# Two-layer modulated transformer with latent attention and index-selected sparse attention

A Trainium2 kernel in raw Bass, and a series of changes to it. Each change is traced through the code, then its result is given.

A prelude block computes the first modulation vectors, the bias tables and the inverse root for the first normalisation, and `nc.Fori(0, DEPTH)` then runs two layers. In the prelude the sixteen `ada` tiles are split between the vector engine, which multiplies and reduces, and gpsimd, whose products the scalar engine sums. In a layer, the sync engine streams weight tiles through a four-slot `ring`, and the tensor engine projects most of them into three rotating PSUM banks `pj` in the order of `bank_jobs`. The scalar and vector engines drain the banks and, with gpsimd, carry out the gates, the normalisations and the attention steps, with the `fillers` placed between steps by `fill_places`. Within a block, every order between engines is set by hand with semaphores: `s_w` for loads, `s_full` and `s_free` for banks, and chains such as `s_pre` for dependent work on one engine.

## The inputs

The reference program's inputs, by name, type and shape:

~~~text
x_prompt: float32 [1, 512, 1024]
x_sample: float32 [1, 32, 1024]
c_prompt: float32 [1, 1024]
c_sample: float32 [1, 1024]
cache_ckv: float32 [2, 1, 512, 256]
cache_krope: float32 [2, 1, 512, 32]
cache_kb: float32 [2, 1, 512, 2, 64]
cache_vb: float32 [2, 1, 512, 2, 64]
cache_kidx: float32 [2, 1, 512, 64]
w_ada: float32 [2, 1024, 3072]
b_ada: float32 [2, 3072]
g_norm: float32 [2, 1024]
w_in: float32 [2, 1024, 5096]
g_qnorm: float32 [2, 384]
w_uq: float32 [2, 384, 768]
g_kvnorm: float32 [2, 256]
w_ukv: float32 [2, 256, 1024]
w_oa: float32 [2, 512, 1024]
w_ob: float32 [2, 512, 1024]
w_out: float32 [2, 1024, 1024]
rel_bias: float32 [32, 8]
g_final: float32 [1024]
~~~

## The kernel

This version passes the check below. Parts that the changes do not touch are left out, as marked.

~~~python
from contextlib import ExitStack
import numpy as np
import concourse.bass as bass
from concourse import mybir
from concourse.alu_op_type import AluOpType as ALU
F32 = mybir.dt.float32
BF16 = mybir.dt.bfloat16
ACT = mybir.ActivationFunctionType
AX = mybir.AxisListType
P = 128
D = 1024
TP, TS = 512, 32
NT = TP + TS
HF = NT // 2
PAST = 512
DEPTH = 2
KD = D // P
NH = 8
NOPE, ROPE, VD = 64, 32, 64
QL, KVL = 384, 256
HD = 64
NBK = 32
EPS = 1e-6
MLA_SCALE = float((NOPE + ROPE) ** -0.5)
DSA_SCALE = float(HD ** -0.5)
IDX_SCALE = float((NH ** -0.5) * (HD ** -0.5))
TOPK_P, TOPK_S = TP // 4, (PAST + TS) // 4
CHUNK = 64
MASKED = 1e30
UNSEEN = -3.0e38
TAKEN = -3.4e38
CUT = -3.2e38
NQ = TP // P
DOFF, ND = 543, 672
EARLY_GB = 2
FIRST_DSA = 2 + NH * NQ
ADA_STEP = 6
RING = 4
SLOT = 8 * 136
O_CQ, O_CKV, O_KR, O_GA, O_QB, O_KB, O_VB, O_QI, O_KI, O_WI, O_GB, O_MA, O_MB = (
    0, 384, 640, 672, 1184, 1696, 1824, 1952, 2464, 2528, 2536, 3048, 4072)
def weight_tiles():
    t = [("kx", 0, P, 1024)] + [("qi", n, P, 1024) for n in range(4)] + [("vw", 0, P, 1088)]
    t += [("ga", n, P, 1024) for n in range(4)] + [("ckv", n, P, 1024) for n in range(2)]
    t += [("cq", n, P, 1024) for n in range(3)] + [("gb", n, P, 1024) for n in range(EARLY_GB)]
    t += [("uk", 0, P, 1024), ("uv", 0, P, 1024)] + [("uq", n, P, 768) for n in range(4)]
    t += [("ukt", n, 64, 1024) for n in range(2)]
    first = {("uvs", 0): 3}
    for s, jobs in fill_places().items():
        for k, n, _ in jobs:
            first.setdefault((k, n), s)
    for n in range(24):
        first["ada", n] = ADA_STEP + 2 * n
    t += [(k, n, P, 1024) for k, n in sorted(first, key=first.get)]
    t += [("wo", n, P, 1024) for n in range(8)] + [("wx", n, P, 1024) for n in range(8)]
    return t
def stored_tiles():
    return sorted(weight_tiles(), key=lambda tile: tile[0] != "ada")
def fill_places():
    places, jobs = {}, fillers()
    dense = len(jobs) - 32
    for i, j in enumerate(jobs):
        places.setdefault(FIRST_DSA + i - dense if i >= dense else i * (FIRST_DSA - 2) // (dense - 1), []).append(j)
    return places
def fillers():
    f = [("gb", t, b) for t in range(EARLY_GB, 4) for b in range(2)]
    f += [("qb", t, b) for t in range(4) for b in range(2)] + [("kb", 0, b) for b in range(2)]
    f += [("ma", t, b) for t in range(8) for b in range(2)]
    f += [("mb", t, b) for t in range(8) for b in range(2)]
    return f
def bank_jobs():
    j = [("kx", 0, b) for b in range(2)] + [("qi", t, b) for t in range(4) for b in range(2)]
    j += [("vw", t, 0) for t in range(5)]
    for k, n in (("ga", 4), ("ckv", 2), ("cq", 3), ("gb", EARLY_GB)):
        j += [(k, t, b) for t in range(n) for b in range(2)]
    j += [("uk", t, 0) for t in range(4)] + [("uv", t, 0) for t in range(4)]
    j += [("uqn", t, b) for t in range(4) for b in range(2)]
    j += [(k, r, b) for r in range(2) for b in range(2) for k in ("uqa", "uqb")]
    j += fillers()
    for f in range(8):
        j += [(k, f, b) for b in range(2) for k in ("ya", "yb")]
    j += [("wx", f, b) for f in range(8) for b in range(2)]
    return j
def attention_steps():
    s = [("ms", m, 0) for m in range(2)]
    s += [("mp", h, i) for h in range(NH) for i in range(NQ)]
    s += [("dp", h, i) for h in range(NH) for i in range(NQ)]
    s += [("ds", g, 0) for g in range(2)]
    return s
def reverse(ap, start, stop):
    dims = [list(d) for d in ap.ap]
    step, n = dims[-1]
    dims[-1] = [-step, stop - start]
    return bass.AP(tensor=ap.tensor, offset=ap.offset + step * (n - 1 - start), ap=dims)
def half(b):
    return slice(b * HF, (b + 1) * HF)
def build(nc, A):
    tiles = weight_tiles()
    slot_of = {(k, n): i % RING for i, (k, n, _, _) in enumerate(tiles)}
    load_no = {(k, n): i // RING + 1 for i, (k, n, _, _) in enumerate(tiles)}
    jobs = bank_jobs()
    job_no = {j: i for i, j in enumerate(jobs)}
    steps = attention_steps()
    NS = len(steps)
    fill_at = fill_places()
    off, offs = 0, {}
    for k, n, p, w in stored_tiles():
        offs[k, n] = off
        off += p * w
    with ExitStack() as ctx:
        def sb(name, shape, dt=F32):
            return ctx.enter_context(nc.sbuf_tensor(name, shape, dt))
        def sem(name):
            return ctx.enter_context(nc.semaphore(name))
        xT = sb("xT", [P, KD, NT])
        hT = sb("hT", [P, KD, NT])
# ... lines 117 to 121 left out
        gate_a = sb("gate_a", [P, 4, NT])
        gate_b = sb("gate_b", [P, 4, NT])
        wide = sb("wide", [P, 4352 + 4096 + 2048])
        q_mla = wide[:, 0:4352].rearrange("p (h t) -> p h t", h=NH)
# ... lines 126 to 186 left out
        pj = [ctx.enter_context(nc.psum_tensor(f"pj{b}", [P, 512], F32)) for b in range(3)]
        ps = ctx.enter_context(nc.psum_tensor("ps", [P, 2, 512], F32))
        turned = ctx.enter_context(nc.psum_tensor("turned", [P, 2, 512], F32))
        pt = [turned[:, b, :] for b in range(2)]
        po = ctx.enter_context(nc.psum_tensor("po", [P, 512], F32))
        def w(kind, n):
            return ring[:, slot_of[kind, n], :]
        def w8(kind, n):
            return w(kind, n)[:, 0:1024].rearrange("p (k c) -> p k c", k=8)
        scratch = nc.dram_tensor("bias_rows", [NH, ND], F32, kind="Internal").ap()
        def modulation(dve, link):
            for g in range(2):
                last = dve.scalar_tensor_tensor(out=mod[:, 0:16, g], in0=mod[:, 0:16, g], scalar=0.5,
                                                in1=b_ada[:, 0:16], op0=ALU.mult, op1=ALU.add)
            link(last)
            for g in range(2):
                last = dve.scalar_tensor_tensor(out=amp[:, :, g], in0=mod[:, 8:16, g], scalar=1.0, in1=g_x[:, :],
                                                op0=ALU.add, op1=ALU.mult)
            link(last)
        s_c = sem("c_loaded")
        s_bias_in = sem("bias_inputs_loaded")
# ... lines 208 to 215 left out
        s_silu = sem("c_silu")
        s_prod = sem("ada_products")
        s_sum = sem("ada_sums")
        s_sq = sem("first_squared")
        s_st = sem("first_summed")
        s_rt = sem("first_root")
        s_pre = sem("prelude_vector")
        ada_pair = [wide[:, 2048 * g:2048 * g + 2048].rearrange("p (a k) -> p a k", a=2) for g in range(5)]
        ada_pair += [ring[:, 2 * g:2 * g + 2, 0:D] for g in range(2)]
        ada_pair += [gate_a.rearrange("p a t -> p (a t)")[:, 0:2 * D].rearrange("p (a k) -> p a k", a=2)]
        pool_tiles = (2, 6, 10)
        summed = ck_s.rearrange("p a t -> p (a t)")[:, 0:D]
        prod = gate_b.rearrange("p a t -> p (a t)")[:, 0:2 * D].rearrange("p (a k) -> p a k", a=2)
        with nc.Block() as block:
            onehot = hT[0:NBK, 6:8, :].rearrange("p a t -> p (a t)")[:, 0:ND]
            masks_f = hT[:, 0, 0:3 * P].rearrange("p (a c) -> p a c", a=3)
            repeat_f = hT[0:TS, 1, 0:P]
            th = hT[:, 2:6, :].rearrange("p a t -> p (a t)")[:, 0:2 * D].rearrange("p (g k) -> p g k", g=2)
            @block.sync
            def _(sp):
                sp.dma_start(silu_c[:, :, :], bass.AP(tensor=A["c"].tensor, offset=0, ap=[[0, P], [D, 2], [1, D]])
                             ).then_inc(s_c, 16)
                for dst, src in ((relb[:, :], A["relb"]), (onehot, A["onehot"])):
                    sp.dma_start(dst, src).then_inc(s_bias_in, 16)
                for g in range(8):
                    o = offs["ada", 2 * g]
                    sp.dma_start(ada_pair[g], A["wts"][DEPTH - 1, o:o + 2 * P * D].rearrange("(a p k) -> p a k", a=2, p=P)
                                 ).then_inc(s_first[g], 16)
                    if g == 1:
                        for dst, src in ((ones[:, :], A["ones"]), (xT[:, :, :], A["xT"])):
                            sp.dma_start(dst, src).then_inc(s_x, 16)
                for dst, src in ((b_ada[:, :], A["b_ada"][DEPTH - 1]), (g_x[:, :], A["g_x"][DEPTH - 1]),
                                 (masks_f, A["masks"]), (repeat_f, A["repeat"]),
                                 (ident[:, :], A["ident"]), (rope_cos[:, :], A["cos"]), (rope_sin[:, :], A["sin"]),
                                 (g_fin[:, :], A["g_fin"])):
                    sp.dma_start(dst, src).then_inc(s_const, 16)
                sp.wait_ge(s_bsb, 1)
                sp.dma_start(scratch, tmp[0:NH, :, :].rearrange("p a t -> p (a t)")[:, 0:ND]).then_inc(s_bout, 16)
                sp.wait_ge(s_bout, 16)
                for h in range(NH):
                    sp.dma_start(bias_p[:, h, :], bass.AP(
                        tensor=scratch.tensor, offset=h * ND + DOFF - 384 - (P - 1), ap=[[1, P], [1, TP]])).then_inc(s_btab, 16)
                for h in range(NH):
                    r, g = h % 4, h // 4
                    sp.dma_start(bias_s[TS * r:TS * r + TS, g, :], bass.AP(
                        tensor=scratch.tensor, offset=h * ND + DOFF - PAST - (TS - 1), ap=[[1, TS], [1, NT]])).then_inc(s_btab, 16)
            @block.tensor
            def _(pe):
                pe.wait_ge(s_bias_in, 32)
                for b in range(2):
                    last = pe.matmul(pt[b][0:NH, 0:ND // 2], relb[:, :], onehot[:, b * ND // 2:(b + 1) * ND // 2],
                                     start=True, stop=True)
                last.then_inc(s_brow, 1)
                for k in range(KD):
                    pe.wait_ge(s_sq, k + 1)
                    for b in range(2):
                        last = pe.matmul(ps[:, b, 0:HF], ones[:, :], squares[:, k % 3, half(b)],
                                         start=(k == 0), stop=(k == KD - 1))
                    last.then_inc(s_st, 1)
            @block.scalar
            def _(act):
                act.wait_ge(s_c, 16)
                act.activation(th, silu_c[:, :, :], ACT.Tanh, scale=0.5).then_inc(s_tanh, 1)
                act.wait_ge(s_brow, 1)
                act.activation(tmp[0:NH, :, :].rearrange("p a t -> p (a t)")[:, 0:ND].rearrange("p (b n) -> p b n", b=2),
                               turned[0:NH, :, 0:ND // 2], ACT.Copy).then_inc(s_bsb, 1)
                act.wait_ge(s_x, 32)
                def tile_sums(n):
                    act.wait_ge(s_prod, n + 1)
                    for g in range(2):
                        act.activation(qb.rearrange("p a t -> p (a t)")[:, 0:D], prod[:, g, :], ACT.Copy,
                                       accum_out=mod[:, pool_tiles[n], g:g + 1]).then_inc(s_sum, 1)
                        act.wait_ge(s_sum, 2 * n + g + 1)
                for k in range(KD):
                    if k % 4 == 0:
                        tile_sums(k // 4)
                    if k >= 3:
                        act.wait_ge(s_st, k - 2)
                    act.activation(squares[:, k % 3, :], xT[:, k, :], ACT.Square).then_inc(s_sq, 1)
                act.wait_ge(s_st, KD)
                act.wait_ge(s_pre, 1)
                act.activation(rstd[0].rearrange("p (b t) -> p b t", b=2), ps[:, :, 0:HF], ACT.Sqrt,
                               bias=eps[:, :], scale=1.0 / D).then_inc(s_rt, 1)
                tile_sums(2)
            @block.gpsimd
            def _(pool):
                pool.wait_ge(s_silu, 1)
                for n, t in enumerate(pool_tiles):
                    pool.wait_ge(s_first[t // 2], 16)
                    if n:
                        pool.wait_ge(s_sum, 2 * n)
                    for g in range(2):
                        last = pool.tensor_tensor(prod[:, g, :], ada_pair[t // 2][:, t % 2, :], silu_c[:, g, :], ALU.mult)
                    last.then_inc(s_prod, 1)
            @block.vector
            def _(dve):
                chain = [0]
                def link(ins):
                    chain[0] += 1
                    ins.then_inc(s_pre, 1)
                    dve.wait_ge(s_pre, chain[0])
                link(dve.memset(eps[:, :], EPS))
                dve.wait_ge(s_tanh, 1)
                dve.scalar_tensor_tensor(out=silu_c[:, :, :], in0=th, scalar=1.0, in1=silu_c[:, :, :],
                                         op0=ALU.add, op1=ALU.mult).then_inc(s_silu, 1)
                dve.wait_ge(s_silu, 1)
                for t in range(16):
                    if t in pool_tiles:
                        continue
                    if t == 15:
                        dve.wait_ge(s_rt, 1)
                        link(dve.reciprocal(rstd[0], rstd[0]))
                    dve.wait_ge(s_first[t // 2], 16)
                    for g in range(2):
                        link(dve.tensor_tensor_reduce(summed, ada_pair[t // 2][:, t % 2, :], silu_c[:, g, :],
                                                      1.0, 0.0, ALU.mult, ALU.add, mod[:, t, g:g + 1]))
                dve.wait_ge(s_const, 128)
                dve.tensor_copy(masks[:, :, :], masks_f)
                dve.tensor_copy(repeat[:, :], repeat_f)
                dve.wait_ge(s_sum, 2 * len(pool_tiles))
                modulation(dve, link)
        s_w = [sem(f"weights_loaded{r}") for r in range(RING)]
        s_par = sem("layer_vectors_loaded")
        s_cache = sem("cache_loaded")
        s_ada = sem("ada_tile_done")
        s_xsq = sem("x_squared")
        s_xst = sem("x_squares_summed")
        s_xrt = sem("x_root_taken")
        s_xin = sem("x_scaled")
# ... lines 345 to 349 left out
        s_kxc = sem("key_copies_ready")
        s_kr8 = sem("rotary_keys_spread")
        s_wi = sem("index_weights_ready")
        s_isc = sem("index_scores_ready")
# ... lines 354 to 357 left out
        s_gad = sem("gate_one_added")
        s_gat = sem("gates_ready")
        s_lat = sem("latents_copied")
        s_lsq = sem("latents_squared")
# ... lines 362 to 395 left out
        def index_banks(n):
            return (ps, turned)[n % 2]
        def index_bank(n):
            return (ps, turned)[n % 4 // 2][:, n % 2, :]
        sample_step = [k in ("ms", "ds") for k, _, _ in steps]
        def both_banks(s):
            return sample_step[s] or (s > 0 and sample_step[s - 1])
# ... lines 403 to 424 left out
        with nc.Fori(0, DEPTH) as layer:
            with nc.Block() as block:
                @block.sync
                def _(sp):
                    for dst, src in ((b_ada, A["b_ada"]), (g_x, A["g_x"]), (g_q, A["g_q"]), (g_kv, A["g_kv"])):
                        sp.dma_start(dst[:, :], src[layer]).then_inc(s_par, 16)
                    for n, (kind, t, p, width) in enumerate(tiles):
                        if n >= RING:
                            sp.wait_ge(*used_up[tiles[n - RING][0:2]])
                        o = offs[kind, t]
                        sp.dma_start(ring[0:p, n % RING, 0:width],
                                     A["wts"][layer, o:o + p * width].rearrange("(p w) -> p w", p=p)
                                     ).then_inc(s_w[n % RING], 16)
                        if n == 3:
                            for dst, src in ((ck_s[:, :, 0:PAST], A["ckT"]), (cv_s[:, 0:4, :], A["ckv"]),
                                             (kr_s[64:96, 0:PAST], A["krT"]), (kb_s[:, 0:PAST], A["kbT"]),
                                             (vb_s[:, 0:4, :], A["vb"]), (ki_s[0:64, 0:PAST], A["kiT"]),
                                             (ki_s[64:128, 0:PAST], A["kiT"])):
                                sp.dma_start(dst, src[layer]).then_inc(s_cache, 16)
                    sp.wait_ge(s_lno, 1)
                    sp.dma_start(A["o_ckv"][layer], ckv[:, :, :]).then_inc(s_out, 16)
                    sp.wait_ge(s_kx, 2)
                    sp.dma_start(A["o_kr"][layer], kr[64:96, :]).then_inc(s_out, 16)
                    sp.wait_ge(s_wi, 5)
                    sp.dma_start(A["o_vbp"][layer], vb[:, :, :]).then_inc(s_out, 16)
                    sp.dma_start(A["o_vbs"][layer], vb_s[0:TS, 4, :]).then_inc(s_out, 16)
                    sp.wait_ge(s_qkb, 10)
                    sp.dma_start(A["o_kb"][layer], kb[:, :]).then_inc(s_out, 16)
                    sp.wait_ge(s_out, 16 * 6)
                @block.tensor
                def _(pe):
                    def loaded(kind, n):
                        pe.wait_ge(s_w[slot_of[kind, n]], 16 * load_no[kind, n])
                    def bank(job):
                        i = job_no[job]
                        if i >= 3:
                            pe.wait_ge(s_free[i % 3], i // 3)
                        return pj[i % 3]
                    def project(job):
                        kind, t, b = job
                        loaded(kind, t)
                        out = bank(job)
                        wt = w8(kind, t)
                        src = mT if kind == "wx" else hT
                        for k in range(KD):
                            last = pe.matmul(out[:, 0:HF], wt[:, k, :], src[:, k, half(b)], start=(k == 0), stop=(k == KD - 1))
                        last.then_inc(s_full, 1)
# ... lines 472 to 492 left out
                    pe.wait_ge(s_kx, 2)
                    for n, (i, h) in enumerate(isteps):
                        if h % 2 == 0 and i == 1:
                            pe.wait_ge(s_iq, 2 * (h // 2) + 2)
# ... lines 497 to 502 left out
                        else:
# ... lines 504 to 510 left out
                            last.then_inc(s_isc, 1)
                    for kind, n in (("ga", 4), ("ckv", 2), ("cq", 3)):
                        for t in range(n):
                            for b in range(2):
                                project((kind, t, b))
                    pe.wait_ge(s_irl, len(isteps))
                    for n in range(5):
                        pe.wait_ge(s_lsq, n + 1)
                        for b in range(2):
                            out = ps[:, b, 0:HF] if n < 2 else pt[b][:, 0:HF]
                            last = pe.matmul(out, ones[:, :], squares[:, n % 3, half(b)],
                                             start=(n in (0, 2)), stop=(n in (1, 4)))
                        last.then_inc(s_lst, 1)
                    for t in range(EARLY_GB):
                        for b in range(2):
                            project(("gb", t, b))
                    pe.wait_ge(s_lno, 1)
                    loaded("uk", 0)
                    wt = w("uk", 0)[:, 0:1024].rearrange("p (c n) -> p c n", c=2)
                    for t in range(4):
                        out = bank(("uk", t, 0))
                        for c in range(2):
                            last = pe.matmul(out[:, 0:TP], wt[:, c, P * t:P * t + P], ckv[:, c, 0:TP],
                                             start=(c == 0), stop=(c == 1))
                        last.then_inc(s_full, 1)
                    loaded("uv", 0)
                    wt = w("uv", 0)[:, 0:1024].rearrange("p (c n) -> p c n", c=2)
                    for t in range(NQ):
                        out = bank(("uv", t, 0))
                        for c in range(2):
                            last = pe.matmul(out[:, :], ckv[:, c, P * t:P * t + P], wt[:, c, :],
                                             start=(c == 0), stop=(c == 1))
                        last.then_inc(s_full, 1)
                    pe.wait_ge(s_lno, 2)
                    for t in range(4):
                        loaded("uq", t // 2)
                        wt = w("uq", t // 2)[:, 0:768].rearrange("p (a c n) -> p a c n", a=2, c=3)
                        for b in range(2):
                            out = bank(("uqn", t, b))
                            for c in range(3):
                                last = pe.matmul(out[:, 0:HF], wt[:, t % 2, c, :], cq[:, c, half(b)],
                                                 start=(c == 0), stop=(c == 2))
                            last.then_inc(s_full, 1)
# ... lines 554 to 577 left out
                    def scores(s):
# ... lines 579 to 595 left out
                        elif kind == "mp":
                            if h == 0 and i == 0:
                                pe.wait_ge(s_kr8, 1)
                                pe.wait_ge(s_kv, 8)
                            pe.matmul(out[:, 0:n], q_mla[0:96, h, P * i:P * i + P], k_mla[0:96, h, 0:n],
# ... lines 601 to 693 left out
                    def squares_of(f):
                        pe.wait_ge(s_xsq, f + 1)
                        for b in range(2):
                            last = pe.matmul(ps[:, b, 0:HF], ones[:, :], squares[:, f % 3, half(b)],
                                             start=(f == 0), stop=(f == 7))
                        last.then_inc(s_xst, 1)
# ... lines 700 to 706 left out
                def _(act):
                    chain = [0]
                    def link(ins):
                        chain[0] += 1
                        ins.then_inc(s_ach, 1)
                        act.wait_ge(s_ach, chain[0])
                    def full(job):
                        i = job_no[job]
                        act.wait_ge(s_full, i + 1)
                        return pj[i % 3]
                    def free(ins, job):
                        ins.then_inc(s_free[job_no[job] % 3], 1)
                    def copy_out(dst, job, scale=1.0):
                        free(act.activation(dst, full(job)[:, 0:HF], ACT.Copy, scale=scale), job)
                    gates = [0]
                    def gate(job):
                        n = gates[0]
                        gates[0] += 1
                        src = full(job)[:, 0:HF]
                        if n >= 2:
                            act.wait_ge(s_gat, n - 1)
                        act.activation(tmp[:, n % 2, 0:HF], src, ACT.Tanh, scale=0.5).then_inc(s_gin, 1)
                        act.activation(tmp[:, n % 2, HF:NT], src, ACT.Copy).then_inc(s_gin, 1)
                        act.wait_ge(s_gin, 2 * n + 2)
                        act.sem_inc(s_free[job_no[job] % 3], 1)
                    for k in range(KD):
                        act.wait_ge(s_xin, k + 1)
                        act.activation(hT[:, k, 0:TP], tmp[:, k % 2, 0:TP], ACT.Identity, bias=mod[:, k, 0:1])
                        act.activation(hT[:, k, TP:NT], tmp[:, k % 2, TP:NT], ACT.Identity,
                                       bias=mod[:, k, 1:2]).then_inc(s_h, 1)
                    for t in range(4):
                        for b in range(2):
                            job = ("qi", t, b)
                            act.activation(qi[:, t, half(b)], full(job)[:, 0:HF], ACT.Copy).then_inc(s_iq, 1)
                            act.wait_ge(s_iq, 2 * t + b + 1)
                            act.sem_inc(s_free[job_no[job] % 3], 1)
# ... lines 743 to 745 left out
                    for t in range(5):
# ... lines 747 to 750 left out
                        act.activation(dst, src[0:m, 0:P], ACT.Copy)
                        act.activation(wi[0:m, t, :], src[0:m, P:P + NH], ACT.Copy, scale=IDX_SCALE).then_inc(s_wi, 1)
                        act.wait_ge(s_wi, t + 1)
                        act.sem_inc(s_free[job_no[job] % 3], 1)
# ... lines 755 to 764 left out
                    for t in range(4):
                        for b in range(2):
                            gate(("ga", t, b))
                    act.wait_ge(s_iac, len(isteps))
                    for n in range(5):
                        kind, t = (("ckv", n) if n < 2 else ("cq", n - 2))
                        dst = (ckv if n < 2 else cq)[:, t, :]
                        for b in range(2):
                            job = (kind, t, b)
                            act.activation(dst[:, half(b)], full(job)[:, 0:HF], ACT.Copy).then_inc(s_lat, 1)
                            act.wait_ge(s_lat, 2 * n + b + 1)
                            act.sem_inc(s_free[job_no[job] % 3], 1)
                        if n >= 3:
                            act.wait_ge(s_lst, n - 2)
                        act.activation(squares[:, n % 3, :], dst, ACT.Square).then_inc(s_lsq, 1)
                    act.wait_ge(s_lst, 2)
                    act.activation(rstd[0].rearrange("p (b t) -> p b t", b=2), ps[:, :, 0:HF], ACT.Sqrt,
                                   bias=eps[:, :], scale=1.0 / KVL).then_inc(s_lrt, 1)
                    act.wait_ge(s_lst, 5)
                    for b in range(2):
                        last = act.activation(rstd[1][:, half(b)], pt[b][:, 0:HF], ACT.Sqrt,
                                              bias=eps[:, :], scale=1.0 / QL)
                    last.then_inc(s_lrt, 1)
                    for t in range(EARLY_GB):
                        for b in range(2):
                            gate(("gb", t, b))
                    act.wait_ge(s_out, 16)
                    for t in range(4):
                        src = full(("uk", t, 0))
                        act.activation(k_mla[0:64, 2 * t, :], src[0:64, :], ACT.Copy)
                        act.activation(k_mla[0:64, 2 * t + 1, :], src[64:128, :], ACT.Copy).then_inc(s_kv, 1)
                        act.wait_ge(s_kv, t + 1)
                        act.sem_inc(s_free[job_no["uk", t, 0] % 3], 1)
                    for t in range(NQ):
                        act.activation(v_mla[:, t, :], full(("uv", t, 0))[:, :], ACT.Copy).then_inc(s_kv, 1)
                        act.wait_ge(s_kv, 4 + t + 1)
                        act.sem_inc(s_free[job_no["uv", t, 0] % 3], 1)
                    for t in range(4):
                        for b in range(2):
                            src = full(("uqn", t, b))
                            act.activation(q_mla[0:64, 2 * t, half(b)], src[0:64, 0:HF], ACT.Copy)
                            act.activation(q_mla[0:64, 2 * t + 1, half(b)], src[64:128, 0:HF], ACT.Copy).then_inc(s_qn, 1)
                            act.wait_ge(s_qn, 2 * t + b + 1)
                            act.sem_inc(s_free[job_no["uqn", t, b] % 3], 1)
                    act.wait_ge(s_ctr, 1)
                    act.activation(cv_s[0:TS, 4, :], pt[0][0:TS, 0:KVL], ACT.Copy).then_inc(s_ctc, 1)
                    act.wait_ge(s_qap, 2)
                    act.activation(qa_s[:, :, :].rearrange("p c n -> p (c n)"), po[:, :], ACT.Copy).then_inc(s_qac, 1)
                    def exp(s):
                        kind, h, i = steps[s]
# ... lines 815 to 826 left out
                        act.activation(dst, src, ACT.Exp, bias=negmax[:, s % 4:s % 4 + 1], scale=scale,
                                       accum_out=total[:, s % 4:s % 4 + 1]).then_inc(s_exp, 1)
                    def turn_out(s):
                        act.wait_ge(s_ptt, s + 1)
                        if s >= 2:
                            act.wait_ge(s_pv, s - 1)
                        if sample_step[s]:
                            act.activation(pT[:, s % 2, 0:4 * P], pt[0][:, :], ACT.Copy)
                            last = act.activation(pT[0:TS, s % 2, 4 * P:5 * P], pt[1][0:TS, 0:P], ACT.Copy)
                        else:
                            n = P * (steps[s][2] + 1)
                            last = act.activation(pT[:, s % 2, 0:n], pt[s % 2][:, 0:n], ACT.Copy)
                        last.then_inc(s_ptc, 1)
# ... lines 840 to 881 left out
                def _(dve):
                    chain = [0]
                    def link(ins):
                        chain[0] += 1
                        ins.then_inc(s_vch, 1)
                        dve.wait_ge(s_vch, chain[0])
                    def full(job):
                        i = job_no[job]
                        dve.wait_ge(s_full, i + 1)
                        return pj[i % 3]
                    def free(ins, job):
                        ins.then_inc(s_free[job_no[job] % 3], 1)
                    for k in range(KD):
# ... lines 895 to 898 left out
                        dve.scalar_tensor_tensor(out=tmp[:, k % 2, TP:NT], in0=xT[:, k, TP:NT], scalar=amp[:, k, 1:2],
                                                 in1=rstd[0][:, TP:NT], op0=ALU.mult, op1=ALU.mult).then_inc(s_xin, 1)
                    dve.wait_ge(s_par, 64)
                    link(dve.tensor_scalar(g_q[:, :], g_q[:, :], MLA_SCALE, None, ALU.mult))
# ... lines 903 to 928 left out
                    def select(i):
                        m = P if i < 4 else TS
                        acc = widx[i][0:m, :]
                        for _ in range((TOPK_P if i < 4 else TOPK_S) // 8):
                            link(dve.max(top8[0:m, :], acc))
                            link(dve.match_replace(acc, top8[0:m, :], acc, TAKEN))
                        dve.tensor_scalar(sel[i][0:m, :], acc, CUT, MASKED, ALU.is_gt, ALU.mult).then_inc(s_sel, 1)
# ... lines 936 to 963 left out
                    def row_max(s):
# ... lines 965 to 972 left out
                        elif kind == "dp":
                            if h == 0 and i == 0:
                                dve.wait_ge(s_btab, 256)
                                dve.wait_ge(s_gat, 16)
                            o = TP - n
                            ins = dve.tensor_tensor_reduce(logit[:, s % 2, 0:n], ps[:, s % 2, 0:n], bias_p[:, h, o:TP],
# ... lines 979 to 984 left out
                    def norm(s):
                        dve.wait_ge(s_exp, s + 1)
                        n = NT if sample_step[s] else P * (steps[s][2] + 1)
                        col = slice(s % 4, s % 4 + 1)
                        link(dve.reciprocal(inv[:, col], total[:, col]))
                        dve.tensor_scalar(probs[:, s % 3, 0:n], probs[:, s % 3, 0:n], inv[:, col], 0.5,
                                          ALU.mult, ALU.mult).then_inc(s_pro, 1)
                    def outputs(s):
# ... lines 993 to 1005 left out
                        else:
# ... lines 1007 to 1010 left out
                            if kind == "mp" and h == 0:
                                dve.wait_ge(s_gat, 8)
                            src = po[rows, :]
                            if kind == "dp":
                                src = reverse(src, 0, TP)
                            dve.tensor_tensor(gt[rows, t, 0:TP], src, gt[rows, t, 0:TP], ALU.mult).then_inc(s_oev, 1)
                    def sample_outputs():
                        dve.wait_ge(s_oat, 1)
                        dve.wait_ge(s_gat, 8)
                        for p in range(2):
                            rows = slice(64 * p, 64 * p + 64)
                            out = gate_a[rows, :, TP:NT]
                            src = po[rows, 0:NH * TS].rearrange("p (t a q) -> p t a q", t=4, a=2)[:, :, p, :]
                            last = dve.tensor_tensor(out, src, out, ALU.mult)
                        last.then_inc(s_oev, 1)
                    def adaptive(n, g):
                        if g == 0:
                            dve.wait_ge(s_w[slot_of["ada", n]], 16 * load_no["ada", n])
                        dve.tensor_tensor_reduce(unread, w("ada", n)[:, 0:D], silu_c[:, g, :],
                                                 1.0, 0.0, ALU.mult, ALU.add, mod[:, n, g:g + 1]).then_inc(s_ada, 1)
                        dve.wait_ge(s_ada, 2 * n + g + 1)
                    for s in range(NS + 4):
# ... lines 1033 to 1076 left out
                    dve.wait_ge(s_xrt, 1)
                    dve.reciprocal(rstd[0], rstd[0]).then_inc(s_vch, 1)
                    dve.drain()
                @block.gpsimd
                def _(pool):
                    pool.wait_ge(s_cache, 16 * 7)
                    pool.wait_ge(s_kx, 2)
                    pool.tensor_copy(ki_s[0:64, TP:NT], ki[0:64, TP:NT])
                    pool.tensor_copy(ki_s[64:128, TP:NT], ki[64:128, TP:NT])
                    pool.tensor_copy(kr_s[64:96, TP:NT], kr[64:96, TP:NT]).then_inc(s_kxc, 1)
                    pool.wait_ge(s_kxc, 1)
                    n = [0]
                    def gate(gt, t, b):
                        k = n[0]
                        n[0] += 1
                        pool.wait_ge(s_gin, 2 * k + 2)
                        th = tmp[:, k % 2, 0:HF]
                        pool.tensor_scalar(th, th, 1.0, None, ALU.add).then_inc(s_gad, 1)
                        pool.wait_ge(s_gad, k + 1)
                        pool.tensor_tensor(gt[:, t, half(b)], th, tmp[:, k % 2, HF:NT], ALU.mult).then_inc(s_gat, 1)
                    for t in range(4):
                        for b in range(2):
                            gate(gate_a, t, b)
                    pool.wait_ge(s_isc, len(isteps))
                    pool.wait_ge(s_gat, 8)
                    for h in range(NH):
                        last = pool.tensor_copy(k_mla[64:96, h, :], kr[64:96, 0:TP])
                    last.then_inc(s_kr8, 1)
                    pool.wait_ge(s_kr8, 1)
                    for t in range(EARLY_GB):
                        for b in range(2):
                            gate(gate_b, t, b)
                    pool.wait_ge(s_qr, 4)
                    pool.wait_ge(s_gat, 8 + 2 * EARLY_GB)
                    pool.wait_ge(s_kr8, 1)
                    pool.tensor_copy(qr_s[64:96, :].rearrange("p (h q) -> p h q", h=NH),
                                     q_mla[64:96, :, TP:NT]).then_inc(s_gch, 1)
                    pool.wait_ge(s_lno, 1)
                    pool.wait_ge(s_gch, 1)
                    pool.tensor_copy(ck_s[:, :, TP:NT], ckv[:, :, TP:NT]).then_inc(s_gch, 1)
                    pool.wait_ge(s_gch, 2)
                    for t in range(EARLY_GB, 4):
                        for b in range(2):
                            gate(gate_b, t, b)
                    pool.wait_ge(s_qkb, 10)
                    pool.tensor_copy(kb_s[:, TP:NT], kb[:, TP:NT]).then_inc(s_gch, 1)
                    pool.tensor_copy(qb_s[:, :].rearrange("p (a q) -> p a q", a=4), qb[:, :, TP:NT]).then_inc(s_gch, 1)
            nc.all_engine_barrier(sems_to_clear=range(min(nums), max(nums) + 1))
        f_y = sem("final_ready")
        f_out = sem("final_stored")
        with nc.Block() as block:
            @block.vector
            def _(dve):
                for k in range(KD):
                    dve.scalar_tensor_tensor(out=hT[:, k, :], in0=xT[:, k, :], scalar=g_fin[:, k:k + 1], in1=rstd[0],
                                             op0=ALU.mult, op1=ALU.mult).then_inc(f_y, 1)
            @block.sync
            def _(sp):
                for k in range(KD):
                    sp.wait_ge(f_y, k + 1)
                    sp.dma_start(A["o_y"][:, k, :], hT[:, k, :]).then_inc(f_out, 16)
                sp.wait_ge(f_out, 16 * KD)
def _rel_bucket(rel):
    half_n, exact = NBK // 2, NBK // 4
    n = np.abs(rel)
    large = exact + (np.log(np.maximum(n, 1).astype(np.float32) / np.float32(exact))
                     / np.float32(np.log(128 / exact)) * np.float32(half_n - exact)).astype(np.int32)
    return np.where(n < exact, n, np.minimum(large, half_n - 1)) + np.where(rel > 0, half_n, 0)
def _constants():
    inv = (np.float32(10000.0) ** (-np.arange(16, dtype=np.float32) / np.float32(16))).astype(np.float32)
# ... lines 1147 to 1154 left out
    return {
        "ones": np.ones((P, P), np.float32), "ident": np.eye(P, dtype=np.float32),
        "masks": np.stack([np.eye(P)[::-1], -np.eye(P), corner], axis=1).astype(np.float32),
        "repeat": np.tile(np.eye(TS)[::-1], (1, 4)).astype(np.float32),
        "cos": np.tile(np.concatenate([cos, cos]), (4, 1)).astype(np.float32),
        "sin": np.tile(np.concatenate([-sin, sin]), (4, 1)).astype(np.float32),
        "onehot": onehot,
    }
def _tile(wm, cols):
    wm = wm[:, cols]
    return wm.reshape(-1, P, wm.shape[1]).transpose(1, 0, 2)
def _weights(l, w_ada, w_in, w_uq, w_ukv, w_oa, w_ob, w_out):
    r = np.arange
    pair = lambda base, t: np.concatenate([base + 64 * t + r(64), base + 64 * (t + 4) + r(64)])
    span = lambda base, t: base + P * t + r(P)
    swap = np.concatenate([r(16, 32), r(16)])
    ukv = w_ukv[l].reshape(KVL, NH, NOPE + VD)
    uk = ukv[:, :, 0:NOPE].reshape(KVL, NH * NOPE)
    uv = ukv[:, :, NOPE:].reshape(KVL, NH * VD)
    ob = w_ob[l].reshape(2, 4, 64, D).transpose(1, 0, 2, 3).reshape(4 * P, D)
    whole = {"uk": _tile(uk, slice(None)), "uv": _tile(uv, slice(None)), "uvs": _tile(uv, slice(None)),
             "vw": _tile(w_in[l], np.concatenate([O_VB + r(P), O_WI + r(NH)])),
             "kx": _tile(w_in[l], np.concatenate([O_KI + r(64), O_KR + r(32), O_KR + swap])),
             "kb": _tile(w_in[l], O_KB + r(P))}
    spans = {"qi": O_QI, "ga": O_GA, "ckv": O_CKV, "cq": O_CQ, "ma": O_MA, "mb": O_MB}
    parts = []
    for kind, t, p, width in stored_tiles():
        if kind == "ada":
            a = w_ada[(l + 1) % DEPTH if t < 16 else l][:, span(0, t)].T
        elif kind in whole:
            a = whole[kind]
        elif kind in spans:
            a = _tile(w_in[l], span(spans[kind], t))
        elif kind in ("gb", "qb"):
            a = _tile(w_in[l], pair(O_GB if kind == "gb" else O_QB, t))
        elif kind == "uq":
            if t < 2:
# ... lines 1192 to 1200 left out
        else:
            a = _tile(w_out[l], span(0, t))
        assert a.size == p * width, kind
        parts.append(np.ascontiguousarray(a).reshape(-1))
    return np.concatenate(parts)
def kernel(x_prompt, x_sample, c_prompt, c_sample, cache_ckv, cache_krope, cache_kb, cache_vb, cache_kidx,
           w_ada, b_ada, g_norm, w_in, g_qnorm, w_uq, g_kvnorm, w_ukv, w_oa, w_ob, w_out, rel_bias, g_final):
# ... lines 1208 to 1214 left out
    def chunks(v):
        return v.reshape(*v.shape[:-1], -1, P).swapaxes(-1, -2)
# ... lines 1217 to 1235 left out
    for name, a in ins.items():
        arrays[f"in_{name}"] = a = np.ascontiguousarray(a)
        A[name] = nc.dram_tensor(f"in_{name}", a.shape, mybir.dt.from_np(a.dtype), kind="ExternalInput").ap()
    for name, shape in outs.items():
        A[name] = nc.dram_tensor(f"out_{name}", shape, F32, kind="ExternalOutput").ap()
# ... lines 1241 to 1256 left out
~~~

## The check

Each version is built for the chip and then run in the instruction-level simulator with its race detector on. The run must end, and the outputs must be finite and agree with the reference within bounds. A version can fail by a data race (a PSUM bank conflict among them), a semaphore race, a deadlock, NaN or inf, wrong values, a read of memory that it has not written, or a refusal by the build. The simulator fills memory that was never written with NaN and refuses most reads of bytes that still belong to an earlier tile.

## Change 1, to the kernel above

~~~diff
--- before.py
+++ after.py
@@ -322,9 +322,6 @@
                 for t in range(16):
                     if t in pool_tiles:
                         continue
-                    if t == 15:
-                        dve.wait_ge(s_rt, 1)
-                        link(dve.reciprocal(rstd[0], rstd[0]))
                     dve.wait_ge(s_first[t // 2], 16)
                     for g in range(2):
                         link(dve.tensor_tensor_reduce(summed, ada_pair[t // 2][:, t % 2, :], silu_c[:, g, :],
@@ -332,6 +329,8 @@
                 dve.wait_ge(s_const, 128)
                 dve.tensor_copy(masks[:, :, :], masks_f)
                 dve.tensor_copy(repeat[:, :], repeat_f)
+                dve.wait_ge(s_rt, 1)
+                link(dve.reciprocal(rstd[0], rstd[0]))
                 dve.wait_ge(s_sum, 2 * len(pool_tiles))
                 modulation(dve, link)
         s_w = [sem(f"weights_loaded{r}") for r in range(RING)]
~~~

The change moves the wait on `s_rt` and the reciprocal of `rstd[0]` from before tile 15 of the prelude's vector loop to after the copies into `masks` and `repeat`. Two things are to be checked: whether every wait on `s_pre` still matches the work that its count stands for, and whether the reciprocal follows the Sqrt and ends before the layer loop reads `rstd[0]`.

`link` adds one to `s_pre` and waits for its own running count, and only the vector engine increments that semaphore. The memset of `eps` is link 1. Thirteen tiles, all but 2, 6 and 10, give two links each and bring the count to 27; the reciprocal is now link 28, and `modulation` makes 29 and 30. The copies into `masks` and `repeat` carry no increment. The one wait from another engine, `act.wait_ge(s_pre, 1)`, still means that `eps` is written.

The Sqrt writes `rstd[0]` and raises `s_rt`, and `dve.wait_ge(s_rt, 1)` stands directly before the reciprocal. The Sqrt waits for `s_st` at 8 and for that memset; the sums between the squares need gpsimd products, which need `s_silu`, `s_first` and `s_sum`. None of these needs vector work later than the `s_silu` instruction, so the wait ends.

The link then holds the vector engine until the reciprocal has completed. The read `in1=rstd[0][:, TP:NT]` in the layer loop is issued by the same engine after that, so it takes the inverse root.

Verdict: it passes the check.

Result: the version passed the check.

## Change 2, on top of change 1

~~~diff
--- before.py
+++ after.py
@@ -32,7 +32,6 @@
 CUT = -3.2e38
 NQ = TP // P
 DOFF, ND = 543, 672
-EARLY_GB = 2
 FIRST_DSA = 2 + NH * NQ
 ADA_STEP = 6
 RING = 4
@@ -42,7 +41,7 @@
 def weight_tiles():
     t = [("kx", 0, P, 1024)] + [("qi", n, P, 1024) for n in range(4)] + [("vw", 0, P, 1088)]
     t += [("ga", n, P, 1024) for n in range(4)] + [("ckv", n, P, 1024) for n in range(2)]
-    t += [("cq", n, P, 1024) for n in range(3)] + [("gb", n, P, 1024) for n in range(EARLY_GB)]
+    t += [("cq", n, P, 1024) for n in range(3)]
     t += [("uk", 0, P, 1024), ("uv", 0, P, 1024)] + [("uq", n, P, 768) for n in range(4)]
     t += [("ukt", n, 64, 1024) for n in range(2)]
     first = {("uvs", 0): 3}
@@ -57,13 +56,12 @@
 def stored_tiles():
     return sorted(weight_tiles(), key=lambda tile: tile[0] != "ada")
 def fill_places():
-    places, jobs = {}, fillers()
-    dense = len(jobs) - 32
-    for i, j in enumerate(jobs):
-        places.setdefault(FIRST_DSA + i - dense if i >= dense else i * (FIRST_DSA - 2) // (dense - 1), []).append(j)
+    places = {}
+    for i, j in enumerate(fillers()):
+        places.setdefault(2 * i if i < 16 else 15 + i if i < 18 else FIRST_DSA + i - 18, []).append(j)
     return places
 def fillers():
-    f = [("gb", t, b) for t in range(EARLY_GB, 4) for b in range(2)]
+    f = [("gb", t, b) for t in range(4) for b in range(2)]
     f += [("qb", t, b) for t in range(4) for b in range(2)] + [("kb", 0, b) for b in range(2)]
     f += [("ma", t, b) for t in range(8) for b in range(2)]
     f += [("mb", t, b) for t in range(8) for b in range(2)]
@@ -71,7 +69,7 @@
 def bank_jobs():
     j = [("kx", 0, b) for b in range(2)] + [("qi", t, b) for t in range(4) for b in range(2)]
     j += [("vw", t, 0) for t in range(5)]
-    for k, n in (("ga", 4), ("ckv", 2), ("cq", 3), ("gb", EARLY_GB)):
+    for k, n in (("ga", 4), ("ckv", 2), ("cq", 3)):
         j += [(k, t, b) for t in range(n) for b in range(2)]
     j += [("uk", t, 0) for t in range(4)] + [("uv", t, 0) for t in range(4)]
     j += [("uqn", t, b) for t in range(4) for b in range(2)]
@@ -223,7 +221,7 @@
         ada_pair = [wide[:, 2048 * g:2048 * g + 2048].rearrange("p (a k) -> p a k", a=2) for g in range(5)]
         ada_pair += [ring[:, 2 * g:2 * g + 2, 0:D] for g in range(2)]
         ada_pair += [gate_a.rearrange("p a t -> p (a t)")[:, 0:2 * D].rearrange("p (a k) -> p a k", a=2)]
-        pool_tiles = (2, 6, 10)
+        pool_tiles = (2, 5, 8, 11, 14)
         summed = ck_s.rearrange("p a t -> p (a t)")[:, 0:D]
         prod = gate_b.rearrange("p a t -> p (a t)")[:, 0:2 * D].rearrange("p (a k) -> p a k", a=2)
         with nc.Block() as block:
@@ -280,15 +278,7 @@
                 act.activation(tmp[0:NH, :, :].rearrange("p a t -> p (a t)")[:, 0:ND].rearrange("p (b n) -> p b n", b=2),
                                turned[0:NH, :, 0:ND // 2], ACT.Copy).then_inc(s_bsb, 1)
                 act.wait_ge(s_x, 32)
-                def tile_sums(n):
-                    act.wait_ge(s_prod, n + 1)
-                    for g in range(2):
-                        act.activation(qb.rearrange("p a t -> p (a t)")[:, 0:D], prod[:, g, :], ACT.Copy,
-                                       accum_out=mod[:, pool_tiles[n], g:g + 1]).then_inc(s_sum, 1)
-                        act.wait_ge(s_sum, 2 * n + g + 1)
                 for k in range(KD):
-                    if k % 4 == 0:
-                        tile_sums(k // 4)
                     if k >= 3:
                         act.wait_ge(s_st, k - 2)
                     act.activation(squares[:, k % 3, :], xT[:, k, :], ACT.Square).then_inc(s_sq, 1)
@@ -296,7 +286,12 @@
                 act.wait_ge(s_pre, 1)
                 act.activation(rstd[0].rearrange("p (b t) -> p b t", b=2), ps[:, :, 0:HF], ACT.Sqrt,
                                bias=eps[:, :], scale=1.0 / D).then_inc(s_rt, 1)
-                tile_sums(2)
+                for n, t in enumerate(pool_tiles):
+                    act.wait_ge(s_prod, n + 1)
+                    for g in range(2):
+                        act.activation(qb.rearrange("p a t -> p (a t)")[:, 0:D], prod[:, g, :], ACT.Copy,
+                                       accum_out=mod[:, t, g:g + 1]).then_inc(s_sum, 1)
+                        act.wait_ge(s_sum, 2 * n + g + 1)
             @block.gpsimd
             def _(pool):
                 pool.wait_ge(s_silu, 1)
@@ -520,9 +515,6 @@
                             last = pe.matmul(out, ones[:, :], squares[:, n % 3, half(b)],
                                              start=(n in (0, 2)), stop=(n in (1, 4)))
                         last.then_inc(s_lst, 1)
-                    for t in range(EARLY_GB):
-                        for b in range(2):
-                            project(("gb", t, b))
                     pe.wait_ge(s_lno, 1)
                     loaded("uk", 0)
                     wt = w("uk", 0)[:, 0:1024].rearrange("p (c n) -> p c n", c=2)
@@ -784,9 +776,6 @@
                         last = act.activation(rstd[1][:, half(b)], pt[b][:, 0:HF], ACT.Sqrt,
                                               bias=eps[:, :], scale=1.0 / QL)
                     last.then_inc(s_lrt, 1)
-                    for t in range(EARLY_GB):
-                        for b in range(2):
-                            gate(("gb", t, b))
                     act.wait_ge(s_out, 16)
                     for t in range(4):
                         src = full(("uk", t, 0))
@@ -1101,12 +1090,7 @@
                     for h in range(NH):
                         last = pool.tensor_copy(k_mla[64:96, h, :], kr[64:96, 0:TP])
                     last.then_inc(s_kr8, 1)
-                    pool.wait_ge(s_kr8, 1)
-                    for t in range(EARLY_GB):
-                        for b in range(2):
-                            gate(gate_b, t, b)
                     pool.wait_ge(s_qr, 4)
-                    pool.wait_ge(s_gat, 8 + 2 * EARLY_GB)
                     pool.wait_ge(s_kr8, 1)
                     pool.tensor_copy(qr_s[64:96, :].rearrange("p (h q) -> p h q", h=NH),
                                      q_mla[64:96, :, TP:NT]).then_inc(s_gch, 1)
@@ -1114,7 +1098,7 @@
                     pool.wait_ge(s_gch, 1)
                     pool.tensor_copy(ck_s[:, :, TP:NT], ckv[:, :, TP:NT]).then_inc(s_gch, 1)
                     pool.wait_ge(s_gch, 2)
-                    for t in range(EARLY_GB, 4):
+                    for t in range(4):
                         for b in range(2):
                             gate(gate_b, t, b)
                     pool.wait_ge(s_qkb, 10)
~~~

The change makes all `gb` projections fillers, respaces the fillers, gives gpsimd five prelude tiles, and sums them after the Sqrt. Two things are to be checked: whether the tensor, scalar and gpsimd engines take the `gb` jobs in one order that the waits on `s_free`, `s_gat` and the ring allow, and whether `prod` is rewritten only after both sums of its previous tile.

`bank_jobs` and the tensor program both go from `cq` (places 27 to 32) to `uk` at 33, so the `s_free` counts stay in step. The `gb` jobs take places 57 to 64, behind `uqa` and `uqb`, at steps 0, 2, up to 14. `weight_tiles` lists each `gb` tile once and sorts it by the first of its steps, so a load waits for the slot of a tile first used no later.

Scalar gates 0 to 7 are `ga` and 8 to 15 `gb`, and gpsimd runs `gate_a` and then `gate_b` in that order. Gates 8 and 9 wait for `s_gat` at 7 and 8, which the `ga` gates supply; gate 10 needs gpsimd's gate 8, fed by scalar gate 8 and standing, like the filler gates before this change, behind the waits on `s_qr` and `s_lno`. `dve.wait_ge(s_gat, 16)` stands at step 34, after every `gb` step.

For product n, gpsimd waits for `s_sum` at 2n: 2, 4, 6 and 8. The scalar engine adds two per tile, so 2n means both halves of product n-1 are summed before `prod` is rewritten. The five tiles reach 10, which the vector engine awaits, and the Sqrt ahead of the sums needs no `s_sum`.

Verdict: it passes the check.

Result: the version passed the check.

## Change 3, on top of change 2

~~~diff
--- before.py
+++ after.py
@@ -278,7 +278,15 @@
                 act.activation(tmp[0:NH, :, :].rearrange("p a t -> p (a t)")[:, 0:ND].rearrange("p (b n) -> p b n", b=2),
                                turned[0:NH, :, 0:ND // 2], ACT.Copy).then_inc(s_bsb, 1)
                 act.wait_ge(s_x, 32)
+                def tile_sums(n):
+                    act.wait_ge(s_prod, n + 1)
+                    for g in range(2):
+                        act.activation(qb.rearrange("p a t -> p (a t)")[:, 0:D], prod[:, g, :], ACT.Copy,
+                                       accum_out=mod[:, pool_tiles[n], g:g + 1]).then_inc(s_sum, 1)
+                        act.wait_ge(s_sum, 2 * n + g + 1)
                 for k in range(KD):
+                    if k % 4 == 0:
+                        tile_sums(k // 4)
                     if k >= 3:
                         act.wait_ge(s_st, k - 2)
                     act.activation(squares[:, k % 3, :], xT[:, k, :], ACT.Square).then_inc(s_sq, 1)
@@ -286,12 +294,7 @@
                 act.wait_ge(s_pre, 1)
                 act.activation(rstd[0].rearrange("p (b t) -> p b t", b=2), ps[:, :, 0:HF], ACT.Sqrt,
                                bias=eps[:, :], scale=1.0 / D).then_inc(s_rt, 1)
-                for n, t in enumerate(pool_tiles):
-                    act.wait_ge(s_prod, n + 1)
-                    for g in range(2):
-                        act.activation(qb.rearrange("p a t -> p (a t)")[:, 0:D], prod[:, g, :], ACT.Copy,
-                                       accum_out=mod[:, t, g:g + 1]).then_inc(s_sum, 1)
-                        act.wait_ge(s_sum, 2 * n + g + 1)
+                tile_sums(2)
             @block.gpsimd
             def _(pool):
                 pool.wait_ge(s_silu, 1)
~~~

The change brings back `tile_sums`, calling it before squares 0 and 4 and once after the Sqrt, in place of the loop over `pool_tiles`. Two things are to be checked: whether `s_sum` reaches every count that gpsimd and the vector engine wait for, and whether the products awaited between the squares never depend on a later square.

`pool_tiles` holds five tiles here: 2, 5, 8, 11 and 14. For product n, gpsimd runs `pool.wait_ge(s_sum, 2 * n)`, so it asks for 2, 4, 6 and 8, and the vector engine asks for `2 * len(pool_tiles)`, which is 10. Only `tile_sums` increments `s_sum`, by two per call. It is called at k = 0, at k = 4 and once after the Sqrt, with n = 0, 1 and 2, so the semaphore ends at 6.

The products awaited between the squares are harmless. `tile_sums(0)` needs `s_prod` at 1, which gpsimd gives after `s_silu` and a load; `tile_sums(1)` needs 2, which gpsimd gives once `s_sum` is 2. Neither depends on a later square, so the squares and the Sqrt finish.

After `tile_sums(2)` the count is 6, and gpsimd writes the product of tile 11 and raises `s_prod` to 4. No scalar instruction waits for that product. Gpsimd then stops before tile 14 at `s_sum` 8, and the vector engine stops before `modulation` at 10. The scalar program has no increment left, so neither wait can end.

Verdict: it deadlocks.

Result: the version deadlocked.

~~~text
DeadlockException: Deadlock detected!
simulate(): machine quiescent with 11 timeline(s) still parked — deadlock:
  The program has branches, so an instruction said to be still to come may never run.
  Core 0: DVE is stuck at I-250 (TensorScalarPtr, kernel.py:197): ada_sums (Sem119) is 6 and must be >= 10. Everything found on this core that adds to it has run; ACT I-157 (Activation, kernel.py:284) is the last in program order.
  Core 0: PL is stuck at I-179 (TensorTensor, kernel.py:306): ada_sums (Sem119) is 6 and must be >= 8. Everything found on this core that adds to it has run; ACT I-157 (Activation, kernel.py:284) is the last in program order.
[cut]
~~~

## Change 4, on top of change 2

~~~diff
--- before.py
+++ after.py
@@ -53,8 +53,6 @@
     t += [(k, n, P, 1024) for k, n in sorted(first, key=first.get)]
     t += [("wo", n, P, 1024) for n in range(8)] + [("wx", n, P, 1024) for n in range(8)]
     return t
-def stored_tiles():
-    return sorted(weight_tiles(), key=lambda tile: tile[0] != "ada")
 def fill_places():
     places = {}
     for i, j in enumerate(fillers()):
@@ -102,7 +100,7 @@
     NS = len(steps)
     fill_at = fill_places()
     off, offs = 0, {}
-    for k, n, p, w in stored_tiles():
+    for k, n, p, w in tiles:
         offs[k, n] = off
         off += p * w
     with ExitStack() as ctx:
@@ -1161,7 +1159,7 @@
              "kb": _tile(w_in[l], O_KB + r(P))}
     spans = {"qi": O_QI, "ga": O_GA, "ckv": O_CKV, "cq": O_CQ, "ma": O_MA, "mb": O_MB}
     parts = []
-    for kind, t, p, width in stored_tiles():
+    for kind, t, p, width in weight_tiles():
         if kind == "ada":
             a = w_ada[(l + 1) % DEPTH if t < 16 else l][:, span(0, t)].T
         elif kind in whole:
~~~

The change removes `stored_tiles`, so that `offs` and `_weights` both lay out the stored weights in the order of `weight_tiles`. Two things are to be checked: whether the offsets in `offs` match the order in which `_weights` appends its parts, and whether the two `ada` tiles that one prelude DMA reads into `ada_pair[g]` are adjacent in `wts`.

`offs` is now built over `tiles`, which is `weight_tiles()`, and `_weights` appends its parts in a loop over `weight_tiles()`. Each part is asserted to have `p * width` elements, so every offset names its own tile. The layer loop loads one tile per DMA from `offs[kind, t]` and stays correct.

The prelude reads differently. One DMA starts at `offs["ada", 2 * g]` and takes `2 * P * D` elements, so `ada_pair[g][:, 1, :]` receives whatever tile is stored next. In `weight_tiles` tile `ada` n has step `ADA_STEP + 2 * n`, and the filler tiles are sorted in among them, ahead on a tie. `ada` 0 is at 6, `gb` 2 at 8, and `ada` 1 at 8 behind it. The same holds for `gb` 3 and `qb` 0 to 3 in pairs 1 to 5, `kb` at 31 in pair 6, and `ma` 1 at 36 in pair 7.

All eight pairs are broken, and the fillers have the same size of `P` by 1024. The eight odd columns of `mod` are products of `silu_c` with projection weights, so the first layer is shifted and scaled wrongly, and every output is computed from that.

Verdict: it gives wrong values.

Result: the version gave wrong values.

~~~text
output 0 (1, 512, 1024): relative error 1.197e+00 (under 2e-2 is asked for); farthest at (0, 450, 350): 17.409141540527344 for -17.38079833984375
output 1 (1, 32, 1024): relative error 1.184e+00 (under 2e-2 is asked for); farthest at (0, 3, 699): 19.607927322387695 for -18.929176330566406
output 2 (2, 1, 512, 256): relative error 8.200e-01 (under 2e-2 is asked for); farthest at (1, 0, 319, 78): -7.173358917236328 for 7.612061500549316
output 3 (2, 1, 512, 32): relative error 8.178e-01 (under 2e-2 is asked for); farthest at (1, 0, 440, 22): -12.434762954711914 for 1.1127381324768066
output 4 (2, 1, 512, 2, 64): relative error 8.192e-01 (under 2e-2 is asked for); farthest at (1, 0, 441, 0, 20): 6.288555145263672 for -8.5748291015625
[cut]
~~~

## Change 5, to the kernel above

~~~diff
--- before.py
+++ after.py
@@ -280,15 +280,7 @@
                 act.activation(tmp[0:NH, :, :].rearrange("p a t -> p (a t)")[:, 0:ND].rearrange("p (b n) -> p b n", b=2),
                                turned[0:NH, :, 0:ND // 2], ACT.Copy).then_inc(s_bsb, 1)
                 act.wait_ge(s_x, 32)
-                def tile_sums(n):
-                    act.wait_ge(s_prod, n + 1)
-                    for g in range(2):
-                        act.activation(qb.rearrange("p a t -> p (a t)")[:, 0:D], prod[:, g, :], ACT.Copy,
-                                       accum_out=mod[:, pool_tiles[n], g:g + 1]).then_inc(s_sum, 1)
-                        act.wait_ge(s_sum, 2 * n + g + 1)
                 for k in range(KD):
-                    if k % 4 == 0:
-                        tile_sums(k // 4)
                     if k >= 3:
                         act.wait_ge(s_st, k - 2)
                     act.activation(squares[:, k % 3, :], xT[:, k, :], ACT.Square).then_inc(s_sq, 1)
@@ -296,7 +288,12 @@
                 act.wait_ge(s_pre, 1)
                 act.activation(rstd[0].rearrange("p (b t) -> p b t", b=2), ps[:, :, 0:HF], ACT.Sqrt,
                                bias=eps[:, :], scale=1.0 / D).then_inc(s_rt, 1)
-                tile_sums(2)
+                for n, t in enumerate(pool_tiles):
+                    act.wait_ge(s_prod, n + 1)
+                    for g in range(2):
+                        act.activation(qb.rearrange("p a t -> p (a t)")[:, 0:D], prod[:, g, :], ACT.Copy,
+                                       accum_out=mod[:, t, g:g + 1]).then_inc(s_sum, 1)
+                        act.wait_ge(s_sum, 2 * n + g + 1)
             @block.gpsimd
             def _(pool):
                 pool.wait_ge(s_silu, 1)
~~~

The change takes the sums of the gpsimd products out of the scalar engine's loop of squares and runs all of them after the prelude's Sqrt. Two things are to be checked: whether nothing that the Sqrt waits for depends on `s_sum`, and whether `prod` is rewritten only after both sums of the previous tile have read it.

The Sqrt waits for `s_st` at 8 and `s_pre` at 1. `s_st` comes from the tensor engine, which waits for `s_sq`; the squares raise `s_sq`, and the only wait left in their loop is for `s_st` at `k - 2`. `s_pre` 1 is the vector engine's first memset. Gpsimd may stand at `s_sum` 2 during all this, but nothing before the Sqrt reads its products. The vector engine's wait on `s_rt` at tile 15 is therefore met, and it asks for `s_sum` only after that loop.

Gpsimd writes both halves of `prod` and raises `s_prod` with the second. By the Trainium skill's "GPSIMD Engine Reference", each core finishes its share of one instruction before the next, so that increment covers both halves. The scalar engine waits for `s_prod` at n+1, sums half 0 and half 1, and each sum raises `s_sum`.

Product n waits for `s_sum` at 2n, that is 2 and 4, which stand for both sums of the tile before. Three tiles give 6, equal to `2 * len(pool_tiles)`, so `modulation` reads columns 2, 6 and 10 complete.

Verdict: it passes the check.

Result: the version passed the check.

## Change 6, to the kernel above

~~~diff
--- before.py
+++ after.py
@@ -57,13 +57,12 @@
 def stored_tiles():
     return sorted(weight_tiles(), key=lambda tile: tile[0] != "ada")
 def fill_places():
-    places, jobs = {}, fillers()
-    dense = len(jobs) - 32
-    for i, j in enumerate(jobs):
-        places.setdefault(FIRST_DSA + i - dense if i >= dense else i * (FIRST_DSA - 2) // (dense - 1), []).append(j)
+    places = {}
+    for i, j in enumerate(fillers()):
+        places.setdefault(2 * i if i < 16 else 15 + i if i < 18 else FIRST_DSA + i - 18, []).append(j)
     return places
 def fillers():
-    f = [("gb", t, b) for t in range(EARLY_GB, 4) for b in range(2)]
+    f = [("gb", t, b) for t in range(4) for b in range(2)]
     f += [("qb", t, b) for t in range(4) for b in range(2)] + [("kb", 0, b) for b in range(2)]
     f += [("ma", t, b) for t in range(8) for b in range(2)]
     f += [("mb", t, b) for t in range(8) for b in range(2)]
@@ -71,7 +70,7 @@
 def bank_jobs():
     j = [("kx", 0, b) for b in range(2)] + [("qi", t, b) for t in range(4) for b in range(2)]
     j += [("vw", t, 0) for t in range(5)]
-    for k, n in (("ga", 4), ("ckv", 2), ("cq", 3), ("gb", EARLY_GB)):
+    for k, n in (("ga", 4), ("ckv", 2), ("cq", 3)):
         j += [(k, t, b) for t in range(n) for b in range(2)]
     j += [("uk", t, 0) for t in range(4)] + [("uv", t, 0) for t in range(4)]
     j += [("uqn", t, b) for t in range(4) for b in range(2)]
~~~

The change lists all four `gb` tiles in `fillers`, drops the early ones from `bank_jobs`, and rewrites the spacing in `fill_places`. Two things are to be checked: whether the engines issue and drain every job once and in `bank_jobs` order, as the counts on `s_full` and `s_free` assume, and whether `slot_of` and `load_no` name the load that each use of a `gb` tile reads.

The tensor program still runs `for t in range(EARLY_GB)` with `project(("gb", t, b))` before `uk`, while `bank_jobs` now holds the `gb` jobs only among the fillers. `("gb", 0, 0)` thus has place 57, where the program's order wants 33. `bank` would ask for `s_free[0]` at 19 with only 33 jobs issued. That fault comes second, because `project` calls `loaded(kind, t)` before `bank(job)`.

`weight_tiles` still lists `gb` 0 and 1 after `cq`, at ring indices 15 and 16, and `first` adds them again through `fill_places`. The dictionaries `slot_of` and `load_no` keep the later entry. After `ukt` at 23 and 24, `gb` 0 is index 25: slot 1, load 7, so `loaded` waits for `s_w[1]` at 112.

Slot 1 has received indices 1, 5, 9, 13 and 17, five loads or 80. The sync engine issues in order and stops at index 19, whose load waits for `used_up` of `gb` 0, the tile at index 15. The matmuls that use `gb` 0 are the ones for which the tensor engine waits for index 25, so each engine waits for the other.

Verdict: it deadlocks.

Result: the version deadlocked.

~~~text
DeadlockException: Deadlock detected!
simulate(): machine quiescent with 15 timeline(s) still parked — deadlock:
  Core 0: PE waits for SP, SP waits for PE.
  The program has branches, so an instruction said to be still to come may never run.
  Core 0: PE is stuck at I-1321 (EventSemaphore, just before kernel.py:469): weights_loaded1 (Sem125) is 80 and must be >= 112. SP I-325 (DMACopy, kerne
~~~

## Change 7, on top of change 2

~~~diff
--- before.py
+++ after.py
@@ -317,6 +317,9 @@
                 for t in range(16):
                     if t in pool_tiles:
                         continue
+                    if t == 15:
+                        dve.wait_ge(s_rt, 1)
+                        link(dve.reciprocal(rstd[0], rstd[0]))
                     dve.wait_ge(s_first[t // 2], 16)
                     for g in range(2):
                         link(dve.tensor_tensor_reduce(summed, ada_pair[t // 2][:, t % 2, :], silu_c[:, g, :],
~~~

The change adds a wait on `s_rt` and a reciprocal of `rstd[0]` before tile 15 of the prelude's vector loop, leaving the later code in place. Two things are to be checked: whether `s_rt` is signalled without needing vector work that comes after this wait, and whether `rstd[0]` holds the reciprocal of the root when the layer loop first reads it.

Only the prelude's Sqrt raises `s_rt`, by one. It waits for `s_st` at 8, which follows from the scalar engine's squares and the tensor engine's matmuls, and for `s_pre` at 1, the memset of `eps` at the head of the vector program. Neither needs tile 15 or anything behind it. Tile 15 is not in `pool_tiles`, so the new branch runs, and its wait ends.

The Sqrt leaves a root r in `rstd[0]`. The new `link(dve.reciprocal(rstd[0], rstd[0]))` turns it into 1/r and waits for completion. After the copies into `masks` and `repeat`, the program has `dve.wait_ge(s_rt, 1)` again, which passes at once because the semaphore still stands at 1. The second `link(dve.reciprocal(rstd[0], rstd[0]))` then turns 1/r back into r.

The layer loop reads `in1=rstd[0][:, TP:NT]` with `op1=ALU.mult`, and so multiplies each token by its root where the normalisation divides by it. Each normalised value is off by a factor of r squared, the mean square of the token plus `EPS`. The first layer works on wrong input, and the second layer inherits its result.

Verdict: it gives wrong values.

Result: the version gave wrong values.

~~~text
output 0 (1, 512, 1024): relative error 6.387e-01 (under 2e-2 is asked for); farthest at (0, 422, 864): -9.288090705871582 for 15.477882385253906
output 1 (1, 32, 1024): relative error 2.833e-01 (under 2e-2 is asked for); farthest at (0, 6, 918): -1.7316313982009888 for -14.555778503417969
output 2 (2, 1, 512, 256): relative error 1.973e-01 (under 2e-2 is asked for); farthest at (1, 0, 222, 31): 3.841736316680908 for -2.4359021186828613
output 3 (2, 1, 512, 32): relative error 1.991e-01 (under 2e-2 is asked for); farthest at (1, 0, 222, 3): 4.856897354125977 for -0.7958444356918335
output 4 (2, 1, 512, 2, 64): relative error 1.974e-01 (under 2e-2 is asked for); farthest at (1, 0, 486, 0, 53): -9.890984535217285 for -3.8765509128570557
[cut]
~~~

## Change 8, on top of change 2

~~~diff
--- before.py
+++ after.py
@@ -221,7 +221,7 @@
         ada_pair = [wide[:, 2048 * g:2048 * g + 2048].rearrange("p (a k) -> p a k", a=2) for g in range(5)]
         ada_pair += [ring[:, 2 * g:2 * g + 2, 0:D] for g in range(2)]
         ada_pair += [gate_a.rearrange("p a t -> p (a t)")[:, 0:2 * D].rearrange("p (a k) -> p a k", a=2)]
-        pool_tiles = (2, 5, 8, 11, 14)
+        pool_tiles = (2, 6, 10)
         summed = ck_s.rearrange("p a t -> p (a t)")[:, 0:D]
         prod = gate_b.rearrange("p a t -> p (a t)")[:, 0:2 * D].rearrange("p (a k) -> p a k", a=2)
         with nc.Block() as block:
~~~

The change sets `pool_tiles` to tiles 2, 6 and 10 in place of five tiles, which gives the vector engine the other thirteen. Two things are to be checked: whether the counts awaited on `s_prod` and `s_sum` follow the length of `pool_tiles` on every engine, and whether each of the sixteen prelude columns of `mod` is written by exactly one engine before `modulation` reads it.

Every loop and count over the gpsimd tiles is written with `pool_tiles`. Gpsimd enumerates three tiles, waits for `s_sum` at 2 and 4, and raises `s_prod` to 3. The scalar loop after the Sqrt enumerates the same three, waits for `s_prod` at 1, 2 and 3, and raises `s_sum` twice each, to 6. The vector engine awaits `2 * len(pool_tiles)`, which is 6. The Sqrt ahead of those sums needs `s_st` and `s_pre` at 1, neither of which needs a sum, so no wait closes a circle.

The vector loop skips `t in pool_tiles` and writes `mod[:, t, g:g + 1]` for the other thirteen tiles; the scalar sums write columns 2, 6 and 10 through `accum_out`. Together these are the sixteen columns, each written by one engine.

The thirteen tiles make 26 links after the memset, so `s_pre` is 27 when the last vector column is complete. The reciprocal makes 28, and the wait for `s_sum` at 6 covers the three scalar columns. `modulation` then reads `mod[:, 0:16, g]` with all of them written.

Verdict: it passes the check.

Result: the version passed the check.
